# A change to a kernel

A Trainium2 kernel in Tile. Each change is traced through the code before it is run; then its result is given, and at the end why.

## The inputs

From the reference program:

~~~python
D_MODEL = 1024
BATCH = 1
SEQ = 256
DEPTH = 2
GRID_W = 64
CTX_LEN = 256
MLA_HEADS = 8
Q_LORA = 256
KV_LORA = 128
NOPE_DIM = 64
ROPE_DIM = 32
V_DIM = 64
ROPE_THETA = 10000.0
Q_BLOCK = 128
SSD_HEADS = 8
SSD_HEAD_DIM = 64
SSD_INNER = SSD_HEADS * SSD_HEAD_DIM
SSD_GROUPS = 2
SSD_STATE = 64
CONV_W = 5
CHUNK = 128
MLA_COLS = Q_LORA + KV_LORA + ROPE_DIM
XBC_DIM = SSD_INNER + 2 * SSD_GROUPS * SSD_STATE
SSD_COLS = SSD_INNER + XBC_DIM + 2 * SSD_HEADS
IN_COLS = MLA_COLS + SSD_COLS
MIX_WIDTH = MLA_HEADS * V_DIM + SSD_INNER
N_GROUPS = 4
EXPERTS_PER_GROUP = 8
N_EXPERTS = N_GROUPS * EXPERTS_PER_GROUP
TOP_K_INNER = 2
EXPERT_FF = 256
EPS = 1e-6
kernel_name = "hybrid_mla_ssd_hmoe_prefix_dit"
~~~

## The kernel

This version passes the check below. Parts that the changes do not touch are left out, as marked.

~~~python
import concourse.bass as bass
import concourse.tile as tile
from concourse import mybir
F32 = mybir.dt.float32
F32R = mybir.dt.float32r
I32 = mybir.dt.int32
AF = mybir.ActivationFunctionType
ALU = mybir.AluOpType
AX = mybir.AxisListType
PSUM = bass.MemoryType.PSUM
DRAM = bass.MemoryType.DRAM
D = 1024
EPS = 1e-6
ATT_SCALE = 96.0 ** -0.5
NE = 32
CAPS = (64, 32)
RING = 1
WHB = 4
BIG_BUFS = 10
LOOK = 3
BIG = 1.0e30
LOAD_TAGS = ("RBBBBBBBBWWWWBB", "RBBBBBBWWWWBBBB")
RAW = ("RRRBRRR", "RBBRRRR")
H2M = "AVAV"
H2A = "GGGGVVVV"
LTG = ("GV", "GV")
WG = ("GV", "GV")
MG = ("GV", "GV")
XKEY = ("gu", 0, 0)
AHEAD = ((1, "B", 1, 0), (3, "B", 0, 1), (3, "B", 1, 1))
SMALL = ({2: 'ccxx', 3: 'pppq', 4: 'yyqj', 8: 'mmMM'}, {4: 'pppq', 7: 'yyqj', 6: 'ccxx', 10: 'saom', 12: 'MMlh', 16: 'kwtt'})
EARLY = 5
QUARTER = {"c": ("cv", 2), "x": ("xw", 2), "p": ("p", 3), "t": ("pT", 2), "y": ("yt", 2), "j": ("jk", 1), "q": ("xp", 2),
           "b": ("bm", 2), "m": ("sml", 2), "M": ("M", 4), "h": ("hx", 1)}
MTAGS = ("pppt", "tyyx")
MSMALL = 5
MBULK = (1, 0, 1, 0, 1, 0, 1, 0, 1, 0, 0, 0, 0, 0)
WOB = ("WWWW", "WWWW")
FB = (11, 5)
BMK = 6
LATE = ((15, 16, 17), ())
PINM = (False, True)
AH = (3, 2)
LK = (0, 1, 3, 6)
WK = 5
MAN = ((11, 16), (99, 99))
GB = 0
OE = "VVVVGGGG"
PIN0 = True
HB = "GV"
TK = (-1, -1, -1, -1, 0, 1, 2, 3)
EADD = ("GGGGGGGG", "GGGG")
SPOS = (13, 12)
EST = ((1, 1, 1), (1, 1, 1))
ET = mybir.EngineType
TAIL_ENG = {ET.PE, ET.DVE, ET.Activation, ET.Pool}
FIN_ENG = {ET.PE, ET.DVE, ET.Activation, ET.Pool}
ME = {ET.PE}
MODS = (((0, 1), (0, 2), (1, 0)), ((1, 1), (1, 2)))
ATT_W = (70.0, 45.0)
SSD_W = (28.0, 15.0)
MOD_W = (28.0, 18.0)
CPK = {}
# ... lines 64 to 67 left out
CPK_W = _o
KC = {}
# ... lines 70 to 74 left out
KC_W = _o
KC_A = KC["kcos"][0]
RPK_W = 152
def _tile_kernel(tc, A, out, dbg=None):
    nc = tc.nc
    pin = tc.keep_in_program_order
    V, S, G, T = nc.vector, nc.scalar, nc.gpsimd, nc.tensor
    from contextlib import ExitStack, nullcontext
    es = ExitStack()
    cp = es.enter_context(tc.tile_pool(name="const", bufs=1))
    P = es.enter_context(tc.tile_pool(name="main", bufs=1))
    psB = es.enter_context(tc.tile_pool(name="psB", bufs=2, space=PSUM))
    psC = es.enter_context(tc.tile_pool(name="psC", bufs=2, space=PSUM))
    psY = es.enter_context(tc.tile_pool(name="psY", bufs=1, space=PSUM))
    psT = es.enter_context(tc.tile_pool(name="psT", bufs=2, space=PSUM))
    psM = es.enter_context(tc.tile_pool(name="psM", bufs=1, space=PSUM))
    dp = es.enter_context(tc.tile_pool(name="dram", bufs=1, space=DRAM))
    def bk():
        return psB.tile([128, 512], F32, tag="bk", name="bk")
    def sc():
        return psC.tile([128, 512], F32, tag="sc", name="sc")
    def py_():
        return psY.tile([128, 512], F32, tag="py", name="py")
    def tp():
        return psT.tile([128, 512], F32, tag="tp", name="tp")
    def md_():
        return psM.tile([128, 512], F32, tag="md", name="md")
    def big(name, dt=F32):
        return P.tile([128, 2048], dt, tag="big", name=name, bufs=BIG_BUFS)
    def wh(name, dt=F32):
        return P.tile([128, 2048], dt, tag="wh", name=name, bufs=WHB)
    def ringt():
        return P.tile([128, 2048], F32, tag="ring", name="ring", bufs=RING)
    def tw(tag, bufs, name, dt=F32):
        return P.tile([128, 512], dt, tag=tag, name=name, bufs=bufs)
    def t4(name):
        return P.tile([128, D], F32, tag="t4", name=name, bufs=2)
    def sm(shape, tag, bufs=1, dt=F32):
        return P.tile(shape, dt, tag=tag, name=tag, bufs=bufs)
# ... lines 114 to 127 left out
    def dump(name, ap):
        if dbg is not None and name in dbg:
            nc.gpsimd.dma_start(dbg[name], ap)
    xs = cp.tile([128, 4, D], F32, name="xs")
    kc = cp.tile([128, KC_A + 256], F32, name="kc")
    kd = cp.tile([128, KC_W - KC_A + CPK_W + RPK_W + 128], F32, name="kd")
# ... lines 134 to 137 left out
    ke = cp.tile([128, 544], F32, name="ke")
    rw, ones, rM = ke[:, 0:288].rearrange("p (k e) -> p k e", k=8), ke[:, 288:416], ke[:, 416:544].rearrange("p (t e) -> p t e", t=4)
    cc = cp.tile([128, 8, 2], F32, name="cc")
    csT = kc[:, KC_A:KC_A + 256].rearrange("p (k m) -> p k m", k=8)
    mhalf = cp.tile([128, 8], F32, name="mhalf")
    rev = cp.tile([128, 32], F32, name="rev")
    revb = cp.tile([128, 4], F32, name="revb")
# ... lines 145 to 154 left out
    def kcs(n):
        o, w = KC[n]
        return kd[:, o - KC_A:o - KC_A + w] if o >= KC_A else kc[:, o:o + w]
    def cps(n, l):
        o, w = CPK[n]
        return cpk[:, o + l * (w // 2):o + (l + 1) * (w // 2)]
# ... lines 161 to 167 left out
    def late_consts(after):
        V.tensor_copy(kc[:, 130:131], after)
        V.tensor_copy(rpk[:, 0, 0:1], after)
        rws[0] = rw
        V.tensor_copy(kd[:, 0:1], after)
        V.tensor_copy(rws[0][:, 0, 0:1], after)
        nc.sync.dma_start(kc[:, 130:KC_A], A["kc"][:, 130:KC_A])
        nc.sync.dma_start(kd[:, 0:kd_c], A["kc"][:, KC_A:])
        nc.sync.dma_start(rpk.rearrange("p l c -> p (l c)"), A["rpk"].to_broadcast([128, 152]))
        nc.sync.dma_start(rws[0], A["rw"][0])
    def rstd_of(ss, n, dim, r=None):
        if r is None:
            r = P.tile([128, 8], F32, tag="rstd", name="rstd", bufs=4)[:, :n]
        G.tensor_scalar(r, ss, 1.0 / dim, EPS, op0=ALU.mult, op1=ALU.add)
        G.tensor_tensor(r, r, mhalf[:, :n], op=ALU.pow)
        return r
    modd = {}
    modT = {}
    def mod_norm1(l, pre=()):
        a1 = cp.tile([128, 2, 8], F32, tag="a1", name="a1", bufs=2)
        b1 = cp.tile([128, 2, 8], F32, tag="b1", name="b1", bufs=2)
        modT[l, "a1"], modT[l, "b1"] = a1, b1
        for b in range(8):
            w = pre[b] if b < len(pre) else rload(A["wm0"][l, b], [128, 8, 256], big("wm") if pre else None)
            pm = md_()
            for k in range(8):
                g = k % 4
                T.matmul(pm[32 * g:32 * g + 32, 0:256], csT[:, k, :], w[:, k], start=(k < 4), stop=(k >= 4))
            mr = tw("bm", 2, "mr")[:, 0:256]
            V.tensor_copy(mr, pm[:, 0:256])
            yield 0.9
# ... lines 199 to 205 left out
    def qload(src, tags, after=None):
        q = []
        for n, a in enumerate(tags):
            if a == "o":
                t = kcs("rope")
            elif a == "k":
                t = kd[:, 0:512]
            elif a == "w":
                t = ke[:, 0:512]
            elif a == "l":
                t = kc[:, KC["le"][0]:KC["le"][0] + 512]
            elif a == "s":
                t2 = sm([128, D], "sact")
                t = t2[:, 0:512]
            elif a == "a":
                t = t2[:, 512:1024]
            else:
                tag, bufs = QUARTER[a]
                t = P.tile([128, 520], F32, tag=tag, name="we", bufs=bufs)[:, 0:512] if a == "q" else tw(tag, bufs, "we")
            if after is not None:
                G.tensor_copy(t[:, 0:1], after)
            nc.sync.dma_start(t, src[:, n * 512:(n + 1) * 512])
            q.append(t)
        return q
    nmod = [0]
    ahead = {}
    def load_ahead(l, point):
        for p, tag, e, h in AHEAD if l else ():
            if p == point:
                v = rload(A["wgu"][1, e, h], [128, 4, 512], {"R": ringt, "B": lambda: big("we"), "W": lambda: wh("we")}[tag]())
                ahead["gu", e, h] = [v[:, n] for n in range(4)]
    def mod_group(l, i, pre=()):
        if i == 0:
            yield from mod_norm1(l)
            return
        pm = md_()
        q = {}
        def chunk(k, ahead=False):
            if k not in q and k < 8:
                src = A["wmod"][l, i - 1, k]
                if k < len(pre):
                    q[k] = [pre[k][:, g * 512:(g + 1) * 512] for g in range(4)]
                elif l and nmod[0] < MSMALL:
                    q[k] = qload(src, MTAGS[k % 2])
                    nmod[0] += 1
                elif not ahead:
                    w = rload(src, [128, 2048])
                    q[k] = [w[:, g * 512:(g + 1) * 512] for g in range(4)]
            return q.get(k)
# ... lines 255 to 272 left out
        V.tensor_tensor(mr, pm, bm, op=ALU.add)
        if i == 2:
            V.scalar_tensor_tensor(mr[0:64], mr[0:64], 1.0, n2[0:64], op0=ALU.add, op1=ALU.mult)
        dt_ = dp.tile([128, 512], F32, tag=f"modd{l}{i}", name=f"modd{l}{i}")
        nc.gpsimd.dma_start(dt_[:], mr)
        modd[l, i] = dt_
# ... lines 279 to 284 left out
        d = cp.tile([128, 2, 8], F32, tag=nm, name=nm)
        modT[l, nm] = d
        for who in range(2):
            V.tensor_copy(d[:, who].rearrange("p (h b) -> p h b", h=2), pv[:, who, sec])
        yield 0.5
    def mod_bcast(l, name, who, dst):
        i, sec = {"g1": (1, 0), "sh2": (1, 1), "a2": (2, 0), "g2": (2, 1)}[name]
        a = 64 * sec + who
        nc.gpsimd.dma_start(dst.rearrange("p (a b) -> p a b", a=2),
                            modd[l, i][a:a + 33:32, :].unsqueeze(0).to_broadcast([128, 2, 512]))
        return dst
    h2d = {}
    fin = {}
    def weave(*streams):
        live = [[g, 0.0, w] for g, w in streams]
        while live:
            cur = min(live, key=lambda e: e[1] / e[2])
            try:
                cur[1] += next(cur[0])
            except StopIteration:
                live.remove(cur)
    def drain(g):
        for _ in g:
            pass
    def take(g, n):
        for _ in range(n):
            next(g, None)
    def chain(*gens):
        for g in gens:
            yield from g
    def heads(ap):
        return ap.rearrange("p (h d) -> p h d", h=8)
    def hb(ap8):
        return ap8.unsqueeze(2).to_broadcast([128, 8, 64])
    def mixer(l):
# ... lines 320 to 330 left out
        def loads(n, after=None):
            while len(wraw) < min(n, 7):
                i = len(wraw)
                wraw.append(rload(wsrc[i], [128, wlen[i]], big("wr") if RAW[l][i] == "B" else ringt(), after))
        def split(hi, lo, src, eng=V):
            S.activation(hi, src, AF.Copy)
            eng.tensor_tensor(lo, src, hi.bitcast(F32), op=ALU.subtract)
        def split_next(engs=(V, V)):
            n = len(wspl)
            w = wlen[n] // 2
            h_, l_ = wh("wh", F32R), wh("wl", F32R)
            for c in range(2):
                p = slice(c * w, (c + 1) * w)
                split(h_[:, p], l_[:, p], wraw[n][:, p], engs[c])
            wspl.append((h_[:, 0:2 * w], l_[:, 0:2 * w]))
        def weights(i):
            loads(i + 2)
            while len(wspl) < min(i + 2 - (i == 0), 7):
                split_next()
                loads(len(wspl) + 1)
            return wspl[i]
        def mm3(o, a, b, start, stop):
            T.matmul(o, a[0], b[0], start=start, stop=False)
            T.matmul(o, a[0], b[1], start=False, stop=False)
            T.matmul(o, a[1], b[0], start=False, stop=stop)
# ... lines 356 to 377 left out
        def lows():
            hLt = [big("hL", F32R).rearrange("p (k t) -> p k t", k=4) for _ in range(2)]
            hL.extend(hLt[k // 4][:, k % 4] for k in range(8))
        def transp(k, keep=None):
            pt = tp() if keep is None else keep
            for t in range(4):
                T.transpose(pt[:, t * 128:(t + 1) * 128], xn[t][:, k * 128:(k + 1) * 128], ident)
            if keep is not None:
                return pt
            if l == 0:
                S.activation(hT[k], pt, AF.Copy)
            else:
                modulate(k, pt)
        def modulate(k, src):
            a1, b1 = modT[l, "a1"], modT[l, "b1"]
            h = hT[k] if l == 0 else tw("M", 4, "hf")
            S.activation(h[:, 0:256], src[:, 0:256], AF.Identity, bias=b1[:, 1, k:k + 1], scale=a1[:, 1, k:k + 1])
            V.tensor_scalar(h[:, 256:512], src[:, 256:512], a1[:, 0, k:k + 1], b1[:, 0, k:k + 1],
                            op0=ALU.mult, op1=ALU.add)
            dump(f"hT{l}_{k}", h)
            split(hH[k], hL[k], h)
# ... lines 399 to 407 left out
            def more(n):
                while len(pre) < min(n, 8):
                    pre.append(rload(A["wm0"][0, len(pre)], [128, 8, 256], big("wm")))
# ... lines 411 to 430 left out
            def turn(k, t):
                if t == 0:
                    pk[k] = tp()
                T.transpose(pk[k][:, t * 128:(t + 1) * 128], xn[t][:, k * 128:(k + 1) * 128], ident)
            def scale(t, eng, h=None):
                c = slice(0, D) if h is None else slice(h * 512, (h + 1) * 512)
                if eng is V:
                    V.tensor_scalar(xn[t][:, c], xs[:, t, c], rx[:, t], None, op0=ALU.mult)
                else:
                    S.activation(xn[t][:, c], xs[:, t, c], AF.Copy, scale=rx[:, t])
# ... lines 441 to 491 left out
        def hs_(k, sl):
            return hH[k][:, sl], hL[k][:, sl]
# ... lines 494 to 512 left out
        def g_xbc(order):
            w = None
            for blk in order:
# ... lines 516 to 524 left out
                xp = P.tile([128, 520], F32, tag="xp", name="xp", bufs=2).rearrange("p (a t) -> p a t", a=2)
# ... lines 526 to 555 left out
        def g_z():
            z_ = big("zt") if ctx_out else kvqa[:, 1024:2048]
            zts.append(z_.rearrange("p (t c) -> p t c", t=len(qtiles)))
            for s in range(2):
                w = [w.rearrange("p (k c) -> p k c", k=8) for w in weights(5 + s)]
                for t in qtiles:
                    pm = bk()
                    for k in range(8):
                        mm3(pm[:, 0:256], hs_(k, slice(t * 128, (t + 1) * 128)), [v[:, k] for v in w], k == 0, k == 7)
                    S.activation(zts[0][:, t - qtiles[0], s * 256:(s + 1) * 256], pm[:, 0:256], AF.Silu)
                    yield 2.6
# ... lines 567 to 609 left out
        def cut(src, o, n, pat=None, **kw):
            v = src[:, o:o + n]
            return v if pat is None else v.rearrange(pat, **kw)
# ... lines 613 to 635 left out
        V.tensor_tensor(krr, krr, krs, op=ALU.add)
# ... lines 637 to 653 left out
        def g_k():
            kTt = big("kT").rearrange("p (i e t) -> p i e t", i=2, e=2)
            kTs.extend(kTt[:, i] for i in range(2))
            vts.append(big("vt").rearrange("p (t c) -> p t c", t=4))
            for i in range(2):
                S.activation(kTs[i][64:128, 0, :], krT[64:128], AF.Copy)
                V.tensor_copy(kTs[i][0:64, 1, :], krT[0:64])
            yield 0.0
        def g_v():
            for t in range(4):
                pm = bk()
                T.matmul(pm, kvaT[:, t * 128:(t + 1) * 128], wkv[:, 512:1024], start=True, stop=True)
                S.activation(vts[0][:, t], pm, AF.Copy)
                yield 0.86
        oTs = []
        def otile(i, t):
            p = t // 2 if l == 0 else 0
            while len(oTs) <= p:
                oTs.append(big("oT"))
            return oTs[p].rearrange("p (k t) -> p k t", k=8)[:, 4 * i:4 * i + 4, (t % 2) * 128:(t % 2 + 1) * 128]
# ... lines 674 to 689 left out
        def scores(kq, t, e):
            kT, qT = kq
            nk = 256 if t < 2 else 512
            pm = sc()
            T.matmul(pm[:, 0:nk], qT[:, e, t * 128:(t + 1) * 128], kT[:, e, 0:nk], start=True, stop=True)
            mx = sm([128, 4], "mx", 4)
            V.reduce_max(mx[:, 1:2], pm[:, 0:nk], axis=AX.X, negate=True)
            p = tw("p", 3, "p")
            S.activation(p[:, 0:nk], pm[:, 0:nk], AF.Exp, bias=mx[:, 1:2], accum_out=mx[:, 2:3])
            V.reciprocal(mx[:, 3:4], mx[:, 2:3])
            V.tensor_scalar(p[:, 0:nk], p[:, 0:nk], mx[:, 3:4], None, op0=ALU.mult)
            return p
        def flip(t, p):
            nk = 256 if t < 2 else 512
            pt = tp()
            for k in range(nk // 128):
                T.transpose(pt[:, k * 128:(k + 1) * 128], p[:, k * 128:(k + 1) * 128], ident)
            pT = tw("pT", 2, "pT")
            S.activation(pT[:, 0:nk], pt[:, 0:nk], AF.Copy)
            return pT
        def attend(a, t, e, pT, py):
            h = 2 * a + e
            nk = 256 if t < 2 else 512
            for k in range(nk // 128):
                T.matmul(py[e * 64:(e + 1) * 64, 0:128], vts[0][:, k, h * 64:(h + 1) * 64], pT[:, k * 128:(k + 1) * 128],
                         start=(k == 0), stop=(k == nk // 128 - 1))
# ... lines 716 to 751 left out
        def g_dt():
# ... lines 753 to 780 left out
            ad = dp.tile([4, 16, 128], F32, tag=f"ad{l}", name=f"ad{l}")
# ... lines 782 to 820 left out
        def g_ssd():
# ... lines 822 to 824 left out
            for t in qtiles:
# ... lines 826 to 862 left out
                for d in range(2):
# ... lines 864 to 869 left out
                    yi = P.tile([128, 520], F32, tag="xp", name="yi", bufs=2)[:, 0:512]
# ... lines 871 to 907 left out
    def route_out(l, oT):
        qt = [0, 1, 2, 3] if l == 0 else [2, 3]
        nT = len(qt)
        tq = slice(qt[0], 4)
        cap = CAPS[l]
        per = 128 // cap
# ... lines 914 to 916 left out
        if l == 0:
            h2d[l] = dp.tile([nT * 128, D], F32, tag=f"h2d{l}", name=f"h2d{l}")
# ... lines 919 to 923 left out
        R = {}
# ... lines 925 to 945 left out
        for who in whos:
# ... lines 947 to 956 left out
        g1 = {}
        def g1_load(who):
            g1[who] = mod_bcast(l, "g1", who, g1t)
        g1_load(whos[0])
        ab = {}
        abt = big("ab") if l == 0 else None
        def ab_load(who):
            t_ = abt
            ab[who] = (mod_bcast(l, "a2", who, t_[:, 0:1024]), mod_bcast(l, "sh2", who, t_[:, 1024:2048]))
# ... lines 966 to 974 left out
        def halves(src, n, th, nh, tl, nl, eng):
            hi = (P.tile([128, 520], F32R, tag=th, name="hi", bufs=nh))[:, 0:n] if th == "xp" else tw(th, nh, "hi", F32R)[:, 0:n]
            lo = (P.tile([128, 520], F32R, tag=tl, name="lo", bufs=nl))[:, 0:n] if tl == "xp" else tw(tl, nl, "lo", F32R)[:, 0:n]
            S.activation(hi, src, AF.Copy)
            eng.tensor_tensor(lo, src, hi.bitcast(F32), op=ALU.subtract)
            return hi, lo
        def mul(t, b, po, tag=("yt", 2)):
            xm[t, b] = tw(*tag, "tmp")
            V.tensor_tensor(xm[t, b], po, g1[1 if t < 2 else 0][:, b * 512:(b + 1) * 512], op=ALU.mult)
        def add(t, b, eng):
            x_ = xs[:, t, b * 512:(b + 1) * 512]
            eng.tensor_tensor(x_, x_, xm.pop((t, b)), op=ALU.add)
        def sqr(t, b):
            S.activation(tw("jk", 1, "junk"), xs[:, t, b * 512:(b + 1) * 512], AF.Square, accum_out=ss2[:, t, b:b + 1])
        def mean(t, b, other):
            G.tensor_scalar((r2 if other else sq)[:, t], ss2[:, t, b:b + 1], 1.0 / D, sq[:, t] if other else EPS,
                            op0=ALU.mult, op1=ALU.add)
        def root(t):
            G.tensor_tensor(r2[:, t], r2[:, t], mhalf[:, 0:1], op=ALU.pow)
        def turn(t, b):
            pt = tp()
            for k in range(4):
                T.transpose(pt[:, k * 128:(k + 1) * 128], xs[:, t, (4 * b + k) * 128:(4 * b + k + 1) * 128], ident)
            pts[t, b] = pt
        def keep(t, b, eng):
            x_ = tw("M", 4, "xT").rearrange("p (k t) -> p k t", k=4)
            src = pts.pop((t, b)).rearrange("p (k t) -> p k t", k=4)
            if eng is V:
                V.tensor_copy(x_, src)
            else:
                S.activation(x_, src, AF.Copy)
            xTs[t, b] = x_
        def rmat(t, b):
            for k in range(4 * b, 4 * b + 4):
                T.matmul(prv[t], xTs[t, b][:, k % 4], rwp[1 if t < 2 else 0][:, k], start=(k == 0), stop=(k == 7))
        xm, pts = {}, {}
        pos = rbank[:, 72:232]
        slt = rbank[:, 232:328]
        oh, oht, hres = {}, [], {}
        lgf, m1f, v8, k8, keyf, Mf, pkf = (R[n] for n in ("lg", "m1", "v8", "k8", "key", "M", "pk"))
        def onehot(t):
            j = t - qt[0]
            for k in range(2):
                if (j % 2, k) == (0, 0):
                    oht.append(tw("pT", 2, "oh"))
                o_ = (j % 2) * 256 + k * 128
                oh[t, k] = oht[-1][:, o_:o_ + 128].rearrange("p (a b) -> p a b", a=per)
                V.tensor_scalar(oh[t, k], iota[:, 0:cap].unsqueeze(1).to_broadcast([128, per, cap]), pkf[:, t, k:k + 1], None, op0=ALU.is_equal)
        def tokens(t):
            j = t - qt[0]
            for k in range(2):
                V.tensor_scalar(R["rv"][:, t, k, 0], keyf[:, t], k8[:, t, k:k + 1], kcs("tok")[:, j:j + 1],
                                op0=ALU.is_equal, op1=ALU.mult)
        def pick(pair):
            s2 = slice(pair[0], pair[0] + 2)
            for t in pair:
                V.scalar_tensor_tensor(lgf[:, t], prv[t], r2[:, t], cbs[:, t], op0=ALU.mult, op1=ALU.add)
# ... lines 1032 to 1037 left out
            for t in pair:
                V.scalar_tensor_tensor(lm[:, t].rearrange("p (g e) -> p g e", g=4), t4_[:, t].unsqueeze(2).to_broadcast([128, 4, 8]),
                                       gr[:, t, 0:1], lgf[:, t, 4:36].rearrange("p (g e) -> p g e", g=4),
                                       op0=ALU.subtract, op1=ALU.add)
# ... lines 1042 to 1051 left out
        def before(pair):
            j = pair[0] - qt[0]
            for i in range(j):
                T.matmul(pos[:, 32 * j:32 * j + 64], ones, Mf[:, i:i + 1].to_broadcast([128, 2, 32]), start=(i == 0), stop=False)
# ... lines 1056 to 1082 left out
        def spread(pair):
            j = pair[0] - qt[0]
            for t in pair:
                for k in range(2):
                    T.matmul(slt[:, 32 * (j // 2):32 * (j // 2) + 32], oh[t, k].rearrange("p a b -> p (a b)"), R["rv"][:, t, k, 0],
                             start=(t % 2 == 0 and k == 0), stop=(t % 2 == 1 and k == 1))
            if j == 0:
                V.tensor_copy(R["sA"], slt[:, 0:32])
        def h2a(t, b, eng):
            c = slice(b * 512, (b + 1) * 512)
            a2b = ab[1 if t < 2 else 0][0]
            if b == 0:
                hres[t] = t4("h2")
                dump(f"x1_{l}_{t}", xs[:, t])
            h2 = hres[t]
            if eng is V:
                V.scalar_tensor_tensor(h2[:, c], xs[:, t, c], r2[:, t], a2b[:, c], op0=ALU.mult, op1=ALU.mult)
            else:
                S.activation(h2[:, c], xs[:, t, c], AF.Copy, scale=r2[:, t])
        def h2p(t, b):
            c = slice(b * 512, (b + 1) * 512)
            if b == 0:
                hres[t] = t4("h2")
            G.tensor_tensor(hres[t][:, c], xs[:, t, c], ab[1 if t < 2 else 0][0][:, c], op=ALU.mult)
        def h2s(t, b):
            h2 = hres[t][:, b * 512:(b + 1) * 512]
            S.activation(h2, h2, AF.Copy, scale=r2[:, t])
        def h2m(t, b):
            c = slice(b * 512, (b + 1) * 512)
            G.tensor_tensor(hres[t][:, c], hres[t][:, c], ab[1 if t < 2 else 0][0][:, c], op=ALU.mult)
        def h2b(t, b, eng):
            c = slice(b * 512, (b + 1) * 512)
            eng.tensor_tensor(hres[t][:, c], hres[t][:, c], ab[1 if t < 2 else 0][1][:, c], op=ALU.add)
        def h2w(t):
            (nc.sync if t < 2 else nc.scalar).dma_start(h2d[l][t * 128:(t + 1) * 128, :], hres[t])
            dump(f"h2_{l}_{t}", hres[t])
        def emit_h2(pair):
            for t in pair:
                m = S if H2M[t] == "A" else V
                for b in range(2):
                    h2a(t, b, m)
                    if m is S:
                        h2m(t, b)
                    h2b(t, b, V if H2A[2 * t + b] == "V" else G)
                h2w(t)
        prev = None
        for pair in pairs:
            last = pair[0] == 2
            banks = {}
            def prod(k, t, b, ops):
                o2, w2 = ops
                if k == 0:
                    banks[b, t] = sc() if b else bk()
                tk = slice((t - pair[0]) * 128, (t - pair[0] + 1) * 128)
                for n, (x, y) in enumerate(((0, 0), (0, 1), (1, 0))):
                    T.matmul(banks[b, t], o2[x][:, tk], w2[b][y], start=(k == 0 and n == 0), stop=(k == 7 and n == 2))
            held = None
            for k in range(8):
                o2 = halves(oT[pair[0] // 2 - qt[0] // 2][:, k], 256, "cv", 2, "xp", 2, G if prev and OE[k] == "G" else V)
                if last and k == 7:
                    lo = P.tile([128, D], F32R, tag="t4", name="lo", bufs=2)
# ... lines 1144 to 1188 left out
        with tc.manual_schedule(engines=TAIL_ENG):
# ... lines 1190 to 1244 left out
        gt4 = sm([128, 2, 4, 1], "gt")
# ... lines 1246 to 1248 left out
        dv = sm([128, 4, 1], "dv")
        gt = gt4[:, :, tq]
        def gates():
            V.tensor_tensor(e4[:, tq], lgf[:, tq, 0:4], m1f[:, tq].to_broadcast([128, nT, 4]), op=ALU.subtract)
            V.tensor_tensor(dv[:, tq], v8[:, tq, 1:2], v8[:, tq, 0:1], op=ALU.subtract)
            S.activation(e4[:, tq], e4[:, tq], AF.Exp)
            S.activation(gt[:, 1], dv[:, tq], AF.Exp)
            V.reduce_sum(pt_[:, tq], e4[:, tq], axis=AX.X)
            V.tensor_scalar(dv[:, tq], gt[:, 1], 1.0, None, op0=ALU.add)
            V.tensor_tensor(pt_[:, tq], pt_[:, tq], dv[:, tq], op=ALU.mult)
            V.reciprocal(gt[:, 0], pt_[:, tq])
            V.tensor_tensor(gt[:, 1], gt[:, 1], gt[:, 0], op=ALU.mult)
        R["gates"] = gates
        if l:
            for t in (2, 3):
                hres[t] = t4("h2")
                dump(f"x1_{l}_{t}", xs[:, t])
                S.activation(hres[t], xs[:, t], AF.Copy, scale=r2[:, t])
        R.update(pos=pos, slt=slt, oh=oh, hres=hres, cap=cap, per=per, nT=nT, qt=qt, onehot=onehot, tokens=tokens)
        return R
    def moe(l, R):
        cap, per, nT, qt = R["cap"], R["per"], R["nT"], R["qt"]
        nb = NE // per
        t0 = qt[0]
        lastl = l == 1
        seq = []
        def add_gu(b, part):
            ex = list(range(b * per, (b + 1) * per))
            if per == 2:
                seq.extend(("gu", e, part) for e in ex)
            else:
                seq.extend(("gu", e, h) for h in range(2) for e in ex[2 * part:2 * part + 2])
        def add_dn(b):
            hs = (0, 1) if lastl and b == nb - 1 else (2,)
            seq.extend(("dn", e, h) for h in hs for e in range(b * per, (b + 1) * per))
        add_gu(0, 0)
        add_gu(0, 1)
        for b in range(nb):
            if b + 1 < nb:
                add_gu(b + 1, 0)
            add_dn(b)
            if b + 1 < nb:
                add_gu(b + 1, 1)
        loaded = {}
        seen = set()
        ptr = [0]
        if l:
            assert all(k in seq for k in ahead)
            loaded.update(ahead)
            seen.update(ahead)
        nslot = [0]
        def load(i, after=None):
            key = seq[i]
            seen.add(key)
            src = A["wgu"][l, key[1], key[2]] if key[0] == "gu" else A["wdn"][l, key[1]]
            if key[0] == "dn" and key[2] < 2:
                w = loaded.get(("dn", key[1], 2))
                if w is None:
                    w = {"B": big, "W": wh, "R": lambda n: ringt()}[LOAD_TAGS[l][nslot[0] % len(LOAD_TAGS[l])]]("we")
                    nslot[0] += 1
                    w = w.rearrange("p (k c) -> p k c", k=2)
# ... lines 1310 to 1322 left out
        def ensure(n):
            while ptr[0] < min(n, len(seq)):
                if seq[ptr[0]] not in seen:
                    load(ptr[0])
                ptr[0] += 1
        def get(*key):
            if key not in loaded:
                ensure(seq.index(key) + 1)
            return loaded.pop(key)
        slt, pos, oh = R["slt"], R["pos"], R["oh"]
        cmi = sm([128, 1], "cmi", 1, I32)
        def count():
            pc = pos[:, 128:160]
            for i, t in enumerate(qt):
                T.matmul(pc, ones, R["M"][:, t], start=(i == 0), stop=(i == nT - 1))
            cmx = sm([128, 1], "cmx")
            V.reduce_max(cmx, pc, axis=AX.X)
            V.tensor_copy(cmi, cmx)
        if l:
            count()
        seen.update(seq[i] for i in list(SMALL[l]) + list(LATE[l]))
# ... lines 1344 to 1349 left out
        rv, gt4, k8, key = R["rv"], R["gt4"], R["k8"], R["key"]
        tid = sm([128, 4, 16], "tid")
# ... lines 1352 to 1354 left out
        if l == 0:
            idx = sm([128, 16], "idx", 1, I32)
            for e in range(per):
                rows = slice(e * cap, (e + 1) * cap)
                V.tensor_tensor(idx[rows, 0:nb], sv[rows, 1, :, e], R["sA"][rows].rearrange("p (b e) -> p b e", e=per)[:, :, e], op=ALU.add)
        def gather(b):
            if l:
                xgs[b] = []
                for j in range(nT):
                    o = (b % 2) * 256 + j * 128
                    q = ptb[:, o:o + 128]
                    V.tensor_scalar(q, iota, R["sid"][:, j, 0, b:b + 1], None, op0=ALU.is_equal)
                    V.scalar_tensor_tensor(q, iota, R["sid"][:, j, 1, b:b + 1], q, op0=ALU.is_equal, op1=ALU.add)
                    xgs[b].append(q)
                return
            xgs[b] = sm([128, D], "sact") if b % 3 == 2 else t4("xg")
            G.indirect_dma_start(out=xgs[b], out_offset=None, in_=h2d[l][:],
                                 in_offset=bass.IndirectOffsetOnAxis(ap=idx[:, b:b + 1], axis=0),
                                 bounds_check=nT * 128 - 1, oob_is_err=False)
# ... lines 1374 to 1383 left out
        if l == 0:
            count()
        def slots():
            R["gates"]()
            if l:
                for t in qt:
                    R["onehot"](t)
                    R["tokens"](t)
            for t in qt:
                for k in range(2):
                    V.tensor_scalar(rv[:, t, k, 1], key[:, t], k8[:, t, k:k + 1], gt4[:, k, t], op0=ALU.is_equal, op1=ALU.mult)
            n = 0
            for t in qt:
                for k in range(2):
                    T.matmul(slt[:, 32 if l else 64:96], oh[t, k].rearrange("p a b -> p (a b)"),
                             rv[:, t, k, 0 if l else 1:2].rearrange("p c e -> p (c e)"), start=(n == 0), stop=(n == 2 * nT - 1))
                    n += 1
            for e in range(per):
                rows = slice(e * cap, (e + 1) * cap)
                V.tensor_copy(gs[rows, 0:nb], sv[rows, 2, :, e])
                if l:
                    V.tensor_copy(tid[rows, 0, 0:nb], sv[rows, 1, :, e])
                else:
                    V.tensor_tensor(tid[rows, 0, 0:nb], sv[rows, 1, :, e], R["sA"][rows].rearrange("p (b e) -> p b e", e=per)[:, :, e], op=ALU.add)
        S.activation(sm([128, 1], "warm"), mhalf[:, 0:1], AF.Silu)
        g2 = {}
        if l == 0:
            g2t = big("g2")
        for who in ((1, 0) if l == 0 else (0,)):
            if l == 0:
                g2_ = mod_bcast(l, "g2", who, g2t[:, who * 1024:(who + 1) * 1024])
                g2[who] = [g2_[:, 0:512], g2_[:, 512:1024]]
            else:
                g2[who] = []
                for h in range(2):
                    g2[who].append(tw("bm", 2, "g2"))
                    a = 64 + 32 * h + who
                    nc.gpsimd.dma_start(g2[who][h], modd[l, 2][a:a + 1, :].to_broadcast([128, 512]))
        fg = xs[:, 0]
        xgT, Pm, pgs, sgs, pds, yss = {}, {}, {}, {}, {}, {}
        comb = [iter(())]
        def step(n=1):
            for _ in range(n):
                next(comb[0], None)
        def stage_b(b):
            xg = xgs.pop(b)
            h_ = []
            for kk in range(2):
                pt = tp()
                x_ = tw("M", 4, "xgT").rearrange("p (k t) -> p k t", k=4)
                for k in range(4):
                    c = slice((4 * kk + k) * 128, (4 * kk + k + 1) * 128)
                    p_ = pt[:, k * 128:(k + 1) * 128]
                    if l:
                        for j, t in enumerate(qt):
                            T.matmul(p_, R["hres"][t][:, c], xg[j], start=(j == 0), stop=(j == nT - 1))
                        a2, b2 = modT[l, "a2"], modT[l, "sh2"]
                        n = 4 * kk + k
                        if k % 2:
                            S.activation(x_[:, k], p_, AF.Identity, bias=b2[:, 0, n:n + 1], scale=a2[:, 0, n:n + 1])
                        else:
                            V.tensor_scalar(x_[:, k], p_, a2[:, 0, n:n + 1], b2[:, 0, n:n + 1], op0=ALU.mult, op1=ALU.add)
                    else:
                        T.transpose(p_, xg[:, c], ident)
                if l == 0:
                    if kk:
                        S.activation(x_, pt.rearrange("p (k t) -> p k t", k=4), AF.Copy)
                    else:
                        V.tensor_copy(x_, pt.rearrange("p (k t) -> p k t", k=4))
                h_.append(x_)
                step(EST[l][0])
            xgT[b] = h_
        def stage_c(b, part):
            if part == 0:
                pgs[b] = bk()
            pg = pgs[b]
            ex = list(range(b * per, (b + 1) * per))
            if per == 2:
                todo = [(part, list(range(2)))]
            else:
                todo = [(h, [2 * part, 2 * part + 1]) for h in range(2)]
            for half, which in todo:
                w = {i: get("gu", ex[i], half) for i in which}
                for k in range(4):
                    for i in which:
                        c = slice(i * cap, (i + 1) * cap)
                        T.matmul(pg[c], xgT[b][half][:, k, c], w[i][k], start=(half == 0 and k == 0), stop=(half == 1 and k == 3))
                    step(EST[l][1])
        def stage_d1(b):
            pg = pgs.pop(b)
            sa = tw("pT", 2, "sa")
            S.activation(sa[:, 0:256], pg[:, 0:256], AF.Silu)
            V.tensor_tensor(sa[:, 0:256], sa[:, 0:256], pg[:, 256:512], op=ALU.mult)
            sgs[b] = sa
        def stage_d2(b):
            sa = sgs[b]
            pt = tp()
            for k in range(2):
                T.transpose(pt[:, k * 128:(k + 1) * 128], sa[:, k * 128:(k + 1) * 128], ident)
            V.tensor_copy(sa[:, 256:512], pt[:, 0:256])
        def stage_d3(b):
            aT = sgs.pop(b)[:, 256:512].rearrange("p (k t) -> p k t", k=2)
            pd = [sc(), sc()]
            pds[b] = pd
            ex = list(range(b * per, (b + 1) * per))
            if lastl and b == nb - 1:
                for h in range(2):
                    for i in range(per):
                        w = get("dn", ex[i], h)
                        for k in range(2):
                            c = slice(i * cap, (i + 1) * cap)
                            T.matmul(pd[h][c], aT[:, k, c], w[2 * k + h], start=(k == 0), stop=(k == 1))
                        yield
                return
            for i0 in range(0, per, 2):
                w = {i: get("dn", ex[i], 2) for i in (i0, i0 + 1)}
                for h in range(2):
                    for k in range(2):
                        for i in (i0, i0 + 1):
                            c = slice(i * cap, (i + 1) * cap)
                            T.matmul(pd[h][c], aT[:, k, c], w[i][2 * k + h], start=(k == 0), stop=(k == 1))
                        step(EST[l][2])
            yield
        def stage_p(b):
            Pm[b] = tw("p", 3, "P", F32R)
            for j in range(nT):
                V.tensor_scalar(Pm[b][:, j * 128:(j + 1) * 128], iota, tid[:, j, b:b + 1], None, op0=ALU.is_equal)
        def stage_y(b, hs=(0, 1)):
            pd = pds[b]
            ys = []
            for h in hs:
                yh = tw("cv", 2, "yh", F32R)
                yl = tw("xw", 2, "yl", F32R)
                S.activation(yh, pd[h], AF.Copy, scale=gs[:, b:b + 1])
                V.scalar_tensor_tensor(yl, pd[h], gs[:, b:b + 1], yh.bitcast(F32), op0=ALU.mult, op1=ALU.subtract)
                ys.append((yh, yl))
            yss[b] = ys
        def stage_e(b, hs=(0, 1), eng=None, alt=False):
            ys = yss.pop(b)
            pm = Pm[b]
            for n, (j, h) in enumerate([(j, h) for h in hs for j in range(nT)]):
                t = qt[j]
                pc = py_() if n % 2 else md_()
                T.matmul(pc, pm[:, j * 128:(j + 1) * 128], ys[h][0], start=True, stop=False)
                T.matmul(pc, pm[:, j * 128:(j + 1) * 128], ys[h][1], start=False, stop=True)
                hs_ = slice(h * 512, (h + 1) * 512)
                tmp = tw("yt", 2, "tmp")
                V.tensor_tensor(tmp, pc, g2[1 if t < 2 else 0][h], op=ALU.mult)
                (eng or (V if EADD[l][n] == "V" or alt and n % 2 else G)).tensor_tensor(xs[:, t, hs_], xs[:, t, hs_], tmp, op=ALU.add)
                yield
        ssx = sm([128, 4, 2], "ssx")
        rx = sm([128, 4, 1], "rx")
        def sqr(t, h, src):
            S.activation(tw("jk", 1, "junk"), src, AF.Square, accum_out=ssx[:, t, h:h + 1])
            G.tensor_scalar(rx[:, t], ssx[:, t, h:h + 1], 1.0 / D, rx[:, t] if h else EPS, op0=ALU.mult, op1=ALU.add)
            if h:
                G.tensor_tensor(rx[:, t], rx[:, t], mhalf[:, 0:1], op=ALU.pow)
        def fold(b, who):
            y = tw("bm", 2, "yf")
            V.scalar_tensor_tensor(y, pds[b][1], gs[:, b:b + 1], g2[who][1], op0=ALU.mult, op1=ALU.mult)
            return y
        def finish(b):
            pm = tw("p", 3, "P32")
            for j in range(nT):
                V.tensor_scalar(pm[:, j * 128:(j + 1) * 128], iota, tid[:, j, b:b + 1], None, op0=ALU.is_equal)
            stage_d1(b)
            stage_p(b)
            stage_d2(b)
            d3 = stage_d3(b)
            if lastl:
                take(d3, per)
                stage_y(b, (0,))
# ... lines 1556 to 1587 left out
            y = {}
            tm, pc = {}, {}
            def heads_():
                stage_y(b, (0,))
                for who in (1, 0):
                    y[who] = fold(b, who)
            def low(t):
                ys = yss[b][0]
                po = py_() if t % 2 else tp()
                T.matmul(po, Pm[b][:, t * 128:(t + 1) * 128], ys[0], start=True, stop=False)
                T.matmul(po, Pm[b][:, t * 128:(t + 1) * 128], ys[1], start=False, stop=True)
                tm[t] = tw(*(("yt", 2) if t % 2 else ("xw", 2)), "tmp")
                V.tensor_tensor(tm[t], po, g2[1 if t < 2 else 0][0], op=ALU.mult)
            def high(t):
                pc[t] = bk()
                T.matmul(pc[t], pm[:, t * 128:(t + 1) * 128], y[1 if t < 2 else 0], start=True, stop=True)
            def add(t, h):
                x_ = xs[:, t, h * 512:(h + 1) * 512]
                (V if h or t == 3 else G).tensor_tensor(x_, x_, pc[t] if h else tm[t], op=ALU.add)
                S.activation(tw("jk", 1, "junk"), x_, AF.Square, accum_out=ssx[:, t, h:h + 1])
            def mean(t, h):
                end = h != (t == 3)
                G.tensor_scalar(rx[:, t], ssx[:, t, h:h + 1], 1.0 / D, rx[:, t] if end else EPS, op0=ALU.mult, op1=ALU.add)
                if end:
                    G.tensor_tensor(rx[:, t], rx[:, t], mhalf[:, 0:1], op=ALU.pow)
            fin.update(heads=heads_, low=low, high=high, add=add, mean=mean, rx=rx)
        stage_b(0)
        stage_c(0, 0)
        slots()
        for j in range(1, nT):
            V.tensor_scalar(tid[:, j, 0:nb], tid[:, 0, 0:nb], -128.0 * j, None, op0=ALU.add)
        stage_c(0, 1)
        for b in range(nb - 1):
            stage_d1(b)
            if b + AH[l] < nb:
                gather(b + AH[l])
            if lastl and b == 2:
                nc.gpsimd.dma_start(fg, A["fg"].to_broadcast([128, D]))
            if b == FB[l]:
                drain(comb[0])
                fallback(l, R, gt4, cmi)
            with tc.manual_schedule(engines=ME) if MAN[l][0] <= b < MAN[l][1] else nullcontext():
                stage_p(b)
                stage_b(b + 1)
                stage_d2(b)
                stage_c(b + 1, 0)
                drain(stage_d3(b))
                drain(comb[0])
                stage_y(b)
                if b == nb - 2:
                    comb[0] = stage_e(b, alt=not lastl)
                stage_c(b + 1, 1)
                if b < nb - 2:
                    comb[0] = stage_e(b)
        drain(comb[0])
        drain(finish(nb - 1))
        pinned[0] = False
        for t in qt:
            dump(f"x2_{l}_{t}", xs[:, t])
    def fallback(l, R, gt4, cmi):
        cap, nT, qt, pk, key, k8 = R["cap"], R["nT"], R["qt"], R["pk"], R["key"], R["k8"]
        t0 = qt[0]
        tq = slice(t0, 4)
        cnt = nc.values_load(cmi[0:1, 0:1], min_val=0, max_val=512)
        with tc.If(cnt > cap):
            rv = P.tile([128, 520], F32, tag="xp", name="fv", bufs=2)[:, 0:512].rearrange("p (t k c e) -> p t k c e", t=4, k=2, c=2)
# ... lines 1654 to 1656 left out
            for k in range(2):
                V.tensor_scalar(ov[:, k, tq], pk[:, tq, k:k + 1], float(cap), None, op0=ALU.is_ge)
            V.tensor_tensor(ov[:, :, tq], ov[:, :, tq], gt4[:, :, tq], op=ALU.mult)
            for t in qt:
                for k in range(2):
# ... lines 1662 to 1713 left out
    for l in range(2):
        oT = mixer(l)
        R = route_out(l, oT)
        moe(l, R)
    es.close()
def _arrays(inputs):
# ... lines 1720 to 1750 left out
    gu = np.stack([f["w_gate"], f["w_up"]], 3)
# ... lines 1752 to 1761 left out
    kcn["iota"] = np.tile(np.arange(128, dtype=f32), (128, 1))
    inv = f32(10000.0) ** (-np.arange(8, dtype=f32) / f32(8))
    row, cl = np.repeat(np.arange(4), 64), np.tile(np.arange(64), 4)
# ... lines 1765 to 1779 left out
def _build(nc, arrays, dbg_shapes=None):
    A = {k: nc.dram_tensor(k, v.shape, mybir.dt.from_np(v.dtype), kind="ExternalInput").ap() for k, v in arrays.items()}
    out = nc.dram_tensor("out", (256, D), F32, kind="ExternalOutput").ap()
    dbg = {k: nc.dram_tensor("dbg_" + k, s, F32, kind="ExternalOutput").ap() for k, s in (dbg_shapes or {}).items()}
    with tile.TileContext(nc) as tc:
        _tile_kernel(tc, A, out, dbg)
def kernel(**inputs):
    import concourse.bacc as bacc
    from concourse.bass_utils import run_bass_kernel_spmd
    arrays = _arrays(inputs)
    nc = bacc.Bacc("TRN2", target_bir_lowering=False, num_devices=1)
    _build(nc, arrays)
    r = run_bass_kernel_spmd(nc, [arrays], core_ids=[0])
    return r.results[0]["out"].reshape(1, 256, D)
~~~

## The check

Each version is built for the chip and then run in the instruction-level simulator with its race detector on. The run must end, and the outputs must be finite and agree with the reference within bounds. A version can fail by a data race, a semaphore race, a deadlock, NaN or inf, wrong values, a read of memory that it has not written, or a refusal by the build. The simulator fills memory that was never written with NaN and refuses most reads of bytes that still belong to an earlier tile. Tile gives a tile its slot at its first write; tiles of one tag take their slots in the order in which the code first writes them, while other ready work may be reordered; a deadlock over slots is found when the kernel is built.

## Change 1, to the kernel above

~~~diff
--- before.py
+++ after.py
@@ -27,8 +27,8 @@
 WG = ("GV", "GV")
 MG = ("GV", "GV")
 XKEY = ("gu", 0, 0)
-AHEAD = ((1, "B", 1, 0), (3, "B", 0, 1), (3, "B", 1, 1))
-SMALL = ({2: 'ccxx', 3: 'pppq', 4: 'yyqj', 8: 'mmMM'}, {4: 'pppq', 7: 'yyqj', 6: 'ccxx', 10: 'saom', 12: 'MMlh', 16: 'kwtt'})
+AHEAD = ((1, "B", 1, 0), (3, "B", 2, 0), (3, "B", 3, 0))
+SMALL = ({2: 'ccxx', 3: 'pppq', 4: 'yyqj', 8: 'mmMM'}, {4: 'pppq', 7: 'yyqj', 6: 'MMlk', 10: 'saom', 12: 'ccxx', 16: 'wttX'})
 EARLY = 5
 QUARTER = {"c": ("cv", 2), "x": ("xw", 2), "p": ("p", 3), "t": ("pT", 2), "y": ("yt", 2), "j": ("jk", 1), "q": ("xp", 2),
            "b": ("bm", 2), "m": ("sml", 2), "M": ("M", 4), "h": ("hx", 1)}
@@ -43,7 +43,6 @@
 AH = (3, 2)
 LK = (0, 1, 3, 6)
 WK = 5
-MAN = ((11, 16), (99, 99))
 GB = 0
 OE = "VVVVGGGG"
 PIN0 = True
@@ -51,7 +50,6 @@
 TK = (-1, -1, -1, -1, 0, 1, 2, 3)
 EADD = ("GGGGGGGG", "GGGG")
 SPOS = (13, 12)
-EST = ((1, 1, 1), (1, 1, 1))
 ET = mybir.EngineType
 TAIL_ENG = {ET.PE, ET.DVE, ET.Activation, ET.Pool}
 FIN_ENG = {ET.PE, ET.DVE, ET.Activation, ET.Pool}
@@ -214,6 +212,8 @@
                 t = ke[:, 0:512]
             elif a == "l":
                 t = kc[:, KC["le"][0]:KC["le"][0] + 512]
+            elif a in "XYUZ":
+                t = xs[:, a in "XY", (a in "YZ") * 512:(a in "YZ") * 512 + 512]
             elif a == "s":
                 t2 = sm([128, D], "sact")
                 t = t2[:, 0:512]
@@ -1016,7 +1016,7 @@
             j = t - qt[0]
             for k in range(2):
                 if (j % 2, k) == (0, 0):
-                    oht.append(tw("pT", 2, "oh"))
+                    oht.append(tw("bm" if l else "pT", 2, "oh"))
                 o_ = (j % 2) * 256 + k * 128
                 oh[t, k] = oht[-1][:, o_:o_ + 128].rearrange("p (a b) -> p a b", a=per)
                 V.tensor_scalar(oh[t, k], iota[:, 0:cap].unsqueeze(1).to_broadcast([128, per, cap]), pkf[:, t, k:k + 1], None, op0=ALU.is_equal)
@@ -1274,10 +1274,7 @@
         seq = []
         def add_gu(b, part):
             ex = list(range(b * per, (b + 1) * per))
-            if per == 2:
-                seq.extend(("gu", e, part) for e in ex)
-            else:
-                seq.extend(("gu", e, h) for h in range(2) for e in ex[2 * part:2 * part + 2])
+            seq.extend(("gu", e, part) for e in ex)
         def add_dn(b):
             hs = (0, 1) if lastl and b == nb - 1 else (2,)
             seq.extend(("dn", e, h) for h in hs for e in range(b * per, (b + 1) * per))
@@ -1407,18 +1404,19 @@
                     V.tensor_tensor(tid[rows, 0, 0:nb], sv[rows, 1, :, e], R["sA"][rows].rearrange("p (b e) -> p b e", e=per)[:, :, e], op=ALU.add)
         S.activation(sm([128, 1], "warm"), mhalf[:, 0:1], AF.Silu)
         g2 = {}
+        def gate2():
+            if l == 0:
+                g2t = big("g2")
+                for who in (1, 0):
+                    g2_ = mod_bcast(l, "g2", who, g2t[:, who * 1024:(who + 1) * 1024])
+                    g2[who] = [g2_[:, 0:512], g2_[:, 512:1024]]
+                return
+            g2[0] = []
+            for h in range(2):
+                g2[0].append(tw("bm", 2, "g2"))
+                nc.gpsimd.dma_start(g2[0][h], modd[l, 2][64 + 32 * h:65 + 32 * h, :].to_broadcast([128, 512]))
         if l == 0:
-            g2t = big("g2")
-        for who in ((1, 0) if l == 0 else (0,)):
-            if l == 0:
-                g2_ = mod_bcast(l, "g2", who, g2t[:, who * 1024:(who + 1) * 1024])
-                g2[who] = [g2_[:, 0:512], g2_[:, 512:1024]]
-            else:
-                g2[who] = []
-                for h in range(2):
-                    g2[who].append(tw("bm", 2, "g2"))
-                    a = 64 + 32 * h + who
-                    nc.gpsimd.dma_start(g2[who][h], modd[l, 2][a:a + 1, :].to_broadcast([128, 512]))
+            gate2()
         fg = xs[:, 0]
         xgT, Pm, pgs, sgs, pds, yss = {}, {}, {}, {}, {}, {}
         comb = [iter(())]
@@ -1451,27 +1449,20 @@
                     else:
                         V.tensor_copy(x_, pt.rearrange("p (k t) -> p k t", k=4))
                 h_.append(x_)
-                step(EST[l][0])
             xgT[b] = h_
         def stage_c(b, part):
             if part == 0:
                 pgs[b] = bk()
             pg = pgs[b]
             ex = list(range(b * per, (b + 1) * per))
-            if per == 2:
-                todo = [(part, list(range(2)))]
-            else:
-                todo = [(h, [2 * part, 2 * part + 1]) for h in range(2)]
-            for half, which in todo:
-                w = {i: get("gu", ex[i], half) for i in which}
-                for k in range(4):
-                    for i in which:
-                        c = slice(i * cap, (i + 1) * cap)
-                        T.matmul(pg[c], xgT[b][half][:, k, c], w[i][k], start=(half == 0 and k == 0), stop=(half == 1 and k == 3))
-                    step(EST[l][1])
+            w = [get("gu", e, part) for e in ex]
+            for k in range(4):
+                for i in range(per):
+                    c = slice(i * cap, (i + 1) * cap)
+                    T.matmul(pg[c], xgT[b][part][:, k, c], w[i][k], start=(part == 0 and k == 0), stop=(part == 1 and k == 3))
         def stage_d1(b):
             pg = pgs.pop(b)
-            sa = tw("pT", 2, "sa")
+            sa = P.tile([128, 520], F32, tag="xp", name="sa", bufs=2)[:, 0:512] if l else tw("pT", 2, "sa")
             S.activation(sa[:, 0:256], pg[:, 0:256], AF.Silu)
             V.tensor_tensor(sa[:, 0:256], sa[:, 0:256], pg[:, 256:512], op=ALU.mult)
             sgs[b] = sa
@@ -1495,14 +1486,12 @@
                             T.matmul(pd[h][c], aT[:, k, c], w[2 * k + h], start=(k == 0), stop=(k == 1))
                         yield
                 return
-            for i0 in range(0, per, 2):
-                w = {i: get("dn", ex[i], 2) for i in (i0, i0 + 1)}
-                for h in range(2):
-                    for k in range(2):
-                        for i in (i0, i0 + 1):
-                            c = slice(i * cap, (i + 1) * cap)
-                            T.matmul(pd[h][c], aT[:, k, c], w[i][2 * k + h], start=(k == 0), stop=(k == 1))
-                        step(EST[l][2])
+            w = [get("dn", e, 2) for e in ex]
+            for h in range(2):
+                for k in range(2):
+                    for i in range(per):
+                        c = slice(i * cap, (i + 1) * cap)
+                        T.matmul(pd[h][c], aT[:, k, c], w[i][2 * k + h], start=(k == 0), stop=(k == 1))
             yield
         def stage_p(b):
             Pm[b] = tw("p", 3, "P", F32R)
@@ -1523,7 +1512,7 @@
             pm = Pm[b]
             for n, (j, h) in enumerate([(j, h) for h in hs for j in range(nT)]):
                 t = qt[j]
-                pc = py_() if n % 2 else md_()
+                pc = (md_, py_, bk)[n % 3]()
                 T.matmul(pc, pm[:, j * 128:(j + 1) * 128], ys[h][0], start=True, stop=False)
                 T.matmul(pc, pm[:, j * 128:(j + 1) * 128], ys[h][1], start=False, stop=True)
                 hs_ = slice(h * 512, (h + 1) * 512)
@@ -1611,25 +1600,29 @@
                 if end:
                     G.tensor_tensor(rx[:, t], rx[:, t], mhalf[:, 0:1], op=ALU.pow)
             fin.update(heads=heads_, low=low, high=high, add=add, mean=mean, rx=rx)
-        stage_b(0)
-        stage_c(0, 0)
-        slots()
-        for j in range(1, nT):
-            V.tensor_scalar(tid[:, j, 0:nb], tid[:, 0, 0:nb], -128.0 * j, None, op0=ALU.add)
-        stage_c(0, 1)
-        for b in range(nb - 1):
-            stage_d1(b)
-            if b + AH[l] < nb:
-                gather(b + AH[l])
-            if lastl and b == 2:
-                nc.gpsimd.dma_start(fg, A["fg"].to_broadcast([128, D]))
-            if b == FB[l]:
-                drain(comb[0])
-                fallback(l, R, gt4, cmi)
-            with tc.manual_schedule(engines=ME) if MAN[l][0] <= b < MAN[l][1] else nullcontext():
+        with tc.manual_schedule(engines=ME):
+            stage_b(0)
+            stage_c(0, 0)
+            slots()
+            for j in range(1, nT):
+                V.tensor_scalar(tid[:, j, 0:nb], tid[:, 0, 0:nb], -128.0 * j, None, op0=ALU.add)
+            if l:
+                gate2()
+            stage_c(0, 1)
+            for b in range(nb - 1):
+                stage_d1(b)
+                if b + AH[l] < nb:
+                    gather(b + AH[l])
+                if lastl and b == 2:
+                    nc.gpsimd.dma_start(fg, A["fg"].to_broadcast([128, D]))
+                if b == FB[l]:
+                    drain(comb[0])
+                    fallback(l, R, gt4, cmi)
                 stage_p(b)
                 stage_b(b + 1)
+                step(2)
                 stage_d2(b)
+                step(2)
                 stage_c(b + 1, 0)
                 drain(stage_d3(b))
                 drain(comb[0])
~~~

### Trace

1. Diff in order.
 - `AHEAD` names layer 1's gu keys (2,0),(3,0) instead of (0,1),(1,1). `SMALL[1]` moves tags: index 6 `MMlk`, 12 `ccxx`, 16 `wttX`.
 - `MAN`, `EST` go.
 - `qload` gains X/Y/U/Z, slices of `xs`.
 - `onehot` in layer 1 moves from tag pT to bm.
 - `add_gu` becomes one form for both layers.
 - The g2 loads move into `gate2`, called after `slots()` in layer 1.
 - `stage_b`, `stage_c`, `stage_d3` lose their `step` calls; c and d3 take all experts at once.
 - `sa` in layer 1 moves from pT to xp.
 - `stage_e` cycles md, py, bk.
 - The whole block loop goes under `tc.manual_schedule(engines=ME)`, PE only, with two `step(2)`.

2. Sequence against consumers. `CAPS = (64, 32)` gives per 2, nb 16 in layer 0 and per 4, nb 8 in layer 1. Layer 1 seq: 0-3 gu(0..3,0); 4-7 gu(0..3,1); 8-11 gu(4..7,0); 12-15 dn(0..3,2); 16-19 gu(4..7,1). `stage_c(b, part)` calls `get("gu", e, part)` for the same four. The ahead keys (1,0),(2,0),(3,0) are indices 1-3, so `assert all(k in seq for k in ahead)` holds, and `XKEY` is index 0. The last block: dn keys 0 and 1, as `stage_d3` asks. Layer 0's seq is unchanged.

3. Accumulation. `start=(part == 0 and k == 0)`, `stop=(part == 1 and k == 3)`. In layer 1 the four experts write `pg[c]` at 32 partitions each, in one bank. Could a start clear a neighbour's bits? The Trainium skill's PSUM page puts the zero region at the bank times the quadrants written, and each slice is exactly one quadrant, so the groups are separate. Cap 64 covers two quadrants each. `pd[h][c]` works the same way. The contraction starts at partition 0 throughout, so there is no second row tile.

4. New operand X. `xs[:, a in "XY", (a in "YZ") * 512:...]` for X is `xs[:, True, 0:512]`; a Python bool serves as integer 1, and the slice is [128,512] F32 as elsewhere. Who still needs `xs[:, 1]` in layer 1? `qt = [2, 3]`; of the printed users `add`, `hres`, and `stage_e` touch t 2 and 3 only, and `fg = xs[:, 0]` is another row. The mixer's norm read it earlier in code, so Tile orders the overwrite. The load lines themselves are left out. On printed lines nothing live is lost.

5. PE program order is the real hazard. Where code now fixes PE order, a tile that waits for a slot freed only by a PE instruction later than one that needs the tile is a cycle. Tag pT in layer 1: index 16 holds two pT tiles until `stage_c(1, 1)`. Had oh or `sa(0)` stayed in pT, `slots()` and `stage_d1(0)` would wait on a later matmul. Both left that tag, so pT has no printed mid-loop claimant.

6. Tag bm, layer 1, bufs 2. `onehot(2)` makes one tile; `onehot(3)` has j=1 and reuses it. Then `gate2` writes two. The second g2 tile takes oh's slot, freed by the last `slots()` matmul on `slt`, which precedes `gate2` in code. g2's first reader is `stage_e(0)` in iteration 1. Order of first writes: oh, g2, g2. `fold` takes its bm tile in the last block. No cycle.

7. Tag xp, layer 1, bufs 2. Indices 4 (`pppq`) and 7 (`yyqj`) each hold one until `stage_c(0, 1)`. `sa(0)` is written in `stage_d1(0)`, after that stage on PE. `sa(b)` dies at `stage_d3(b)`. `fallback` at b=5 opens with `sa(5)` live and its own `fv` in xp: two tiles, two slots, since `sa(4)` died in iteration 4. Whether more xp tiles live inside `fallback` stands in left-out lines, which cannot be judged.

8. Other small tags, layer 1. M, bufs 4: `MM` of index 6 until `stage_c(0, 1)`, plus two of `stage_b(0)`; `stage_b(1)` follows that release. p: index 4 released before `stage_p(0)`. cv/xw: index 12 is dn(0), released by `stage_d3(0)`, before `stage_y(0)`. yt, jk: index 7 released at `stage_c(0, 1)`. sact, sml: index 10 is gu(6,0), used by `stage_c(1, 0)`; layer 1's `gather` takes no sact. k and l overlay constants; `tokens` reads `kcs("tok")`, whose offset is not printed, and k already was an overlay at index 16.

9. Layer 0 from block 0 under PE order. seq: 2,3 gu(·,1) of block 0; 4,5 gu of block 1; 6,7 dn; 8,9. `ccxx` and `pppq` free at `stage_c(0, 1)`. `yyqj` frees at `stage_c(1, 0)`, before `stage_e(0)` exists. `mmMM` keeps two M until `stage_c(1, 1)`; `stage_b(0)` has the other two, freed by `stage_c(0, 1)`, then `stage_b(1)` takes them. oh occupies two pT; `slots()` frees them before `stage_d1(0)`. `gather(3)` takes a t4 slot freed by `stage_b(0)`. All closed by earlier PE work.

10. Tag bk, bufs 2, with the new use. Iteration b: pg(b) is released by `stage_d1(b)`; stage_e steps n=0 md, 1 py, then n=2 bk, 3 md; `stage_c(b+1, 0)` takes bk; the drain does n=4 py, 5 bk, 6 md, 7 py. n=5 needs n=2's bank, freed by the DVE multiply whose only inputs are earlier. pg(b+1) holds the other bank, and next iteration's n=2 again reuses the e bank. At b=14 stage_e drains with pg(15) holding one: same. Layer 1 has n 0..3, one bk. For the first trip `comb` is an empty iterator.

11. psC and psT. `stage_d3(b)` needs the banks `stage_y(b-1)` read; Activation and DVE do that without later PE output. The cv tiles for `stage_y(b)` are freed by stage_e(b-1), drained just before. The p tag: Pm(b-1) and Pm(b), two of three. Closed.

12. Weight rings. Apart from the `SMALL` and `LATE` ones, loads follow seq, and PE consumes in seq order. A stage wants four at once: `WWWW` fits `WHB` 4, B fits ten, R occurs once in fifteen. Holds.

13. `tc.If` now sits inside manual scheduling; formerly `fallback` came just before the `with`. Only PE is pinned, and the If is a discrete unit at its code place. Nothing printed forbids the nesting. Its predicate `cmi` was computed long before. Any left-out reader of `EST` would fail, but every printed one is gone.

14. Weighing. No printed line yields a fault. The riskiest new access is `sa` in xp beside `fv` and the q loads; `stage_c(0, 1)` before `stage_d1(0)` and `stage_d3(4)` before iteration 5 close it. What remains is a slot cycle from left-out lines or a refusal of the nested If. The forecast is a pass, with deadlock as the main alternative.

Verdict before the run: it passes the check (chance of passing: 73 in 100).

### Result

The version passed the check.

## Why change 1 passed

A near version deadlocked:

~~~text
DeadlockException: Deadlock detected!
Tile rv_7124 (needed by I-7608, InstTensorScalarPtr from kernel.py::1026) is waiting for a slot of tag 'hx' of pool 'main' (bufs=1); all of that tag's slots are held by we_7508.
Tile oh_7605 (needed by I-7606, InstTensorScalarPtr from kernel.py::1022) is waiting for a slot of tag 'pT' of pool 'main' (bufs=2); all of that tag's slots are held by we_7512, we_7514.
Tile ring_7829 (needed by I-7830, InstDMACopy from kernel.py::122) is waiting for a slot of tag 'ring' (without tag= or offset=, a tile's tag is its name) of pool 'main' (bufs=1); all of that tag's slots are held by ring_7465.
[cut]
~~~

From that version to this one (the hunks that bear on the fault; 7 others are left out):

~~~diff
--- before.py
+++ after.py
@@ -29,5 +29,5 @@
 XKEY = ("gu", 0, 0)
 AHEAD = ((1, "B", 1, 0), (3, "B", 2, 0), (3, "B", 3, 0))
-SMALL = ({2: 'ccxx', 3: 'pppq', 4: 'yyqj', 8: 'mmMM'}, {4: 'pppq', 7: 'yyqj', 6: 'ccxx', 10: 'saom', 12: 'MMlh', 16: 'kwtt'})
+SMALL = ({2: 'ccxx', 3: 'pppq', 4: 'yyqj', 8: 'mmMM'}, {4: 'pppq', 7: 'yyqj', 6: 'MMlk', 10: 'saom', 12: 'ccxx', 16: 'wttX'})
 EARLY = 5
 QUARTER = {"c": ("cv", 2), "x": ("xw", 2), "p": ("p", 3), "t": ("pT", 2), "y": ("yt", 2), "j": ("jk", 1), "q": ("xp", 2),
@@ -215,4 +213,6 @@
             elif a == "l":
                 t = kc[:, KC["le"][0]:KC["le"][0] + 512]
+            elif a in "XYUZ":
+                t = xs[:, a in "XY", (a in "YZ") * 512:(a in "YZ") * 512 + 512]
             elif a == "s":
                 t2 = sm([128, D], "sact")
@@ -1017,5 +1017,5 @@
             for k in range(2):
                 if (j % 2, k) == (0, 0):
-                    oht.append(tw("pT", 2, "oh"))
+                    oht.append(tw("bm" if l else "pT", 2, "oh"))
                 o_ = (j % 2) * 256 + k * 128
                 oh[t, k] = oht[-1][:, o_:o_ + 128].rearrange("p (a b) -> p a b", a=per)
@@ -1408,16 +1405,17 @@
         S.activation(sm([128, 1], "warm"), mhalf[:, 0:1], AF.Silu)
         g2 = {}
+        def gate2():
+            if l == 0:
+                g2t = big("g2")
+                for who in (1, 0):
+                    g2_ = mod_bcast(l, "g2", who, g2t[:, who * 1024:(who + 1) * 1024])
+                    g2[who] = [g2_[:, 0:512], g2_[:, 512:1024]]
+                return
+            g2[0] = []
+            for h in range(2):
+                g2[0].append(tw("bm", 2, "g2"))
+                nc.gpsimd.dma_start(g2[0][h], modd[l, 2][64 + 32 * h:65 + 32 * h, :].to_broadcast([128, 512]))
         if l == 0:
-            g2t = big("g2")
-        for who in ((1, 0) if l == 0 else (0,)):
-            if l == 0:
-                g2_ = mod_bcast(l, "g2", who, g2t[:, who * 1024:(who + 1) * 1024])
-                g2[who] = [g2_[:, 0:512], g2_[:, 512:1024]]
-            else:
-                g2[who] = []
-                for h in range(2):
-                    g2[who].append(tw("bm", 2, "g2"))
-                    a = 64 + 32 * h + who
-                    nc.gpsimd.dma_start(g2[who][h], modd[l, 2][a:a + 1, :].to_broadcast([128, 512]))
+            gate2()
         fg = xs[:, 0]
         xgT, Pm, pgs, sgs, pds, yss = {}, {}, {}, {}, {}, {}
@@ -1459,15 +1456,12 @@
             pg = pgs[b]
             ex = list(range(b * per, (b + 1) * per))
-            todo = [(part, list(range(per)))]
-            for half, which in todo:
-                w = {i: get("gu", ex[i], half) for i in which}
-                for k in range(4):
-                    for i in which:
-                        c = slice(i * cap, (i + 1) * cap)
-                        T.matmul(pg[c], xgT[b][half][:, k, c], w[i][k], start=(half == 0 and k == 0), stop=(half == 1 and k == 3))
-                    step(EST[l][1])
+            w = [get("gu", e, part) for e in ex]
+            for k in range(4):
+                for i in range(per):
+                    c = slice(i * cap, (i + 1) * cap)
+                    T.matmul(pg[c], xgT[b][part][:, k, c], w[i][k], start=(part == 0 and k == 0), stop=(part == 1 and k == 3))
         def stage_d1(b):
             pg = pgs.pop(b)
-            sa = tw("pT", 2, "sa")
+            sa = P.tile([128, 520], F32, tag="xp", name="sa", bufs=2)[:, 0:512] if l else tw("pT", 2, "sa")
             S.activation(sa[:, 0:256], pg[:, 0:256], AF.Silu)
             V.tensor_tensor(sa[:, 0:256], sa[:, 0:256], pg[:, 256:512], op=ALU.mult)
@@ -1610,40 +1601,27 @@
                     G.tensor_tensor(rx[:, t], rx[:, t], mhalf[:, 0:1], op=ALU.pow)
             fin.update(heads=heads_, low=low, high=high, add=add, mean=mean, rx=rx)
-        man = tc.manual_schedule(engines=ME) if l else nullcontext()
-        man.__enter__()
-        stage_b(0)
-        stage_c(0, 0)
-        slots()
-        for j in range(1, nT):
-            V.tensor_scalar(tid[:, j, 0:nb], tid[:, 0, 0:nb], -128.0 * j, None, op0=ALU.add)
-        stage_c(0, 1)
-        for b in range(nb - 1):
-            stage_d1(b)
-            if b + AH[l] < nb:
-                gather(b + AH[l])
-            if lastl and b == 2:
-                nc.gpsimd.dma_start(fg, A["fg"].to_broadcast([128, D]))
-            if b == FB[l]:
-                drain(comb[0])
-                fallback(l, R, gt4, cmi)
+        with tc.manual_schedule(engines=ME):
+            stage_b(0)
+            stage_c(0, 0)
+            slots()
+            for j in range(1, nT):
+                V.tensor_scalar(tid[:, j, 0:nb], tid[:, 0, 0:nb], -128.0 * j, None, op0=ALU.add)
             if l:
+                gate2()
+            stage_c(0, 1)
+            for b in range(nb - 1):
+                stage_d1(b)
+                if b + AH[l] < nb:
+                    gather(b + AH[l])
+                if lastl and b == 2:
+                    nc.gpsimd.dma_start(fg, A["fg"].to_broadcast([128, D]))
+                if b == FB[l]:
+                    drain(comb[0])
+                    fallback(l, R, gt4, cmi)
                 stage_p(b)
                 stage_b(b + 1)
                 step(2)
                 stage_d2(b)
-                stage_c(b + 1, 0)
-                drain(stage_d3(b))
-                drain(comb[0])
-                stage_y(b)
-                if b == nb - 2:
-                    comb[0] = stage_e(b)
-                stage_c(b + 1, 1)
-                if b < nb - 2:
-                    comb[0] = stage_e(b)
-                continue
-            with tc.manual_schedule(engines=ME) if MAN[l][0] <= b < MAN[l][1] else nullcontext():
-                stage_p(b)
-                stage_b(b + 1)
-                stage_d2(b)
+                step(2)
                 stage_c(b + 1, 0)
                 drain(stage_d3(b))
~~~

The easiest place to break is layer 1's `slots()`. It runs `onehot` and `tokens` before its matmuls, and PE is pinned to code order by `tc.manual_schedule(engines=ME)`.

In the near version index 16, gu(4,1), is `'kwtt'` and fills both `pT` slots until `stage_c(1, 1)`. Index 12, dn(0,2), is `'MMlh'` and holds the only `hx` slot until `stage_d3(0)`. Both PE users come after the `slots()` matmuls, which need `oh` and `rv`. The message shows this: `oh_7605` waits on `we_7512, we_7514`, and `rv_7124` waits on `we_7508`. The `ring` wait is likely a consequence.

Here `tw("bm" if l else "pT", 2, "oh")` takes `oh` out of `pT`, and `12: 'ccxx'` with `6: 'MMlk'` leaves no layer 1 `h`. `gate2()` after `slots()` keeps the two g2 tiles from holding `bm` first. `sa` moves to `xp`, because `stage_d1(0)` also precedes `stage_c(1, 1)`.

The earlier passing kernel has the same `MMlh`, `kwtt` and `pT` lines. `MAN` (99, 99) left layer 1's PE order free there, so those matmuls could go before the `slots()` ones (likely; no run isolates it). The rule comes from the message and the stated slot rule. The near version failed while it was being built, so it never ran; no run shown here is on a chip.

The trace in hindsight. The forecast was right. Step 5 decided it: it found the `pT` half of the near version's cycle, "index 16 holds two pT tiles until `stage_c(1, 1)`", and step 6 closed the replacement tag `bm`. The gap is `hx`: step 8 lists the small tags but leaves out the removed `h` and the `rv` tile that needs it, whose allocation is in left-out lines. Recounted and correct: gu(4,1) at 16, dn(0,2) at 12, bk at n=2 and n=5. Steps 7 and 13 left open the tiles inside `fallback` and the If under manual scheduling; the result settles that both build and pass the check. Step 8's place of `tok` against the overlays is settled only for the simulator.

To carry over. When a change pins PE order around code that allocates tiles, list for each tag the prefetched tiles whose releasing matmul comes later in that order, and check that every tile of that tag which PE work ahead of that matmul needs still finds a free slot, single-slot tags included.
